# A change to a kernel

A Trainium2 kernel in Tile. Each change is traced through the code before it is run; then its result is given, and at the end why.

## The inputs

From the reference program:

~~~python
D_MODEL = 1024
BATCH = 1
SEQ = 1024
DEPTH = 1
HEAD_DIM = 64
A_Q_HEADS = 8
A_KV_HEADS = 2
B_HEADS = 8
D_MIX = (A_Q_HEADS + B_HEADS) * HEAD_DIM
A_Q_W = A_Q_HEADS * HEAD_DIM
A_KV_W = A_KV_HEADS * HEAD_DIM
B_W = B_HEADS * HEAD_DIM
D_IN = A_Q_W + 2 * A_KV_W + 3 * B_W
WINDOW = 128
BLOCK = 128
ROT_DIMS = HEAD_DIM // 4
ROPE_THETA = 500000.0
GRID_W = 64
NA_ROWS_MAX = 8
NA_COLS = 16
N_EXPERTS = 32
TOP_K = 4
D_FF = 1024
SWIGLU_LIMIT = 7.0
SWIGLU_ALPHA = 1.702
MOE_BLOCK = 128
EPS = 1e-5
NEG = -1e30
kernel_name = "hybrid_swa_natten_moe_adaln"
_first_inputs = setup_inputs
_narrow_inputs = setup_inputs
_drawn_inputs = setup_inputs
def setup_inputs(seed: int = 0) -> dict:
    key = jax.random.key(seed)
    ks = jax.random.split(key, 20)
    f32 = jnp.float32
    nrm = lambda k, shape, sc: jax.random.normal(k, shape, f32) * sc
    return {
        "x": nrm(ks[0], (BATCH, SEQ, D_MODEL), 1.0),
        "c": nrm(ks[1], (BATCH, D_MODEL), 1.0),
        "w_ada": nrm(ks[2], (DEPTH, D_MODEL, 6 * D_MODEL), D_MODEL ** -0.5),
        "b_ada": nrm(ks[3], (DEPTH, 6 * D_MODEL), 0.02),
        "w_in": nrm(ks[4], (DEPTH, D_MODEL, D_IN), D_MODEL ** -0.5),
        "sink": nrm(ks[5], (DEPTH, A_Q_HEADS), 1.0),
        "rpb": nrm(ks[6], (DEPTH, B_HEADS, 2 * NA_ROWS_MAX - 1, 2 * NA_COLS - 1), 0.5),
        "g_out_a": 1.0 + nrm(ks[7], (DEPTH, A_Q_W), 0.02),
        "g_out_b": 1.0 + nrm(ks[8], (DEPTH, B_W), 0.02),
        "w_out": nrm(ks[9], (DEPTH, D_MIX, D_MODEL), D_MIX ** -0.5),
        "w_router": nrm(ks[10], (DEPTH, D_MODEL, N_EXPERTS), D_MODEL ** -0.5),
        "b_router": nrm(ks[11], (DEPTH, N_EXPERTS), 0.01),
        "w_gate_up": nrm(ks[12], (DEPTH, N_EXPERTS, D_MODEL, 2 * D_FF), D_MODEL ** -0.5),
        "b_gate_up": nrm(ks[13], (DEPTH, N_EXPERTS, 2 * D_FF), 0.01),
        "w_down": nrm(ks[14], (DEPTH, N_EXPERTS, D_FF, D_MODEL), D_FF ** -0.5),
        "b_down": nrm(ks[15], (DEPTH, N_EXPERTS, D_MODEL), 0.01),
        "g_final": 1.0 + nrm(ks[16], (D_MODEL,), 0.02),
    }
def setup_inputs(seed=0):
    import zlib
    import numpy as np
    out = dict(_first_inputs(seed))
    spreads = {}
    factors = {}
    for name, (base, spread) in spreads.items():
        noise = np.random.default_rng([zlib.crc32(name.encode()), seed]).standard_normal(out[name].shape)
        drawn = base * np.exp(spread * noise) if base else spread * noise
        out[name] = __import__('jax').numpy.asarray(drawn.astype(out[name].dtype))
    for name, factor in factors.items():
        out[name] = (out[name] * factor).astype(out[name].dtype)
    return out
def setup_inputs(seed=0):
    out = dict(_narrow_inputs(seed))
    wider = {'sink': 6.69,
     'g_out_a': 3.14,
     'g_out_b': 3.15,
     'b_gate_up': 12.0,
     'b_down': 12.0,
     'g_final': 3.26}
    for name, times in wider.items():
        mean = out[name].mean()
        out[name] = (mean + times * (out[name] - mean)).astype(out[name].dtype)
    return out
def setup_inputs(seed=0):
    import zlib
    import numpy as np
    out = dict(_drawn_inputs(seed))
    spreads = {}
    factors = {}
    for name, (base, spread) in spreads.items():
        noise = np.random.default_rng([zlib.crc32(name.encode()), seed]).standard_normal(out[name].shape)
        drawn = base * np.exp(spread * noise) if base else spread * noise
        out[name] = __import__('jax').numpy.asarray(drawn.astype(out[name].dtype))
    for name, factor in factors.items():
        out[name] = (out[name] * factor).astype(out[name].dtype)
    return out
~~~

## The kernel

This version passes the check below. Parts that the changes do not touch are left out, as marked.

~~~python
import numpy as np
import concourse.bass as bass
from concourse import mybir
F32 = mybir.dt.float32
F32R = mybir.dt.float32r
I32 = mybir.dt.int32
U32 = mybir.dt.uint32
AF = mybir.ActivationFunctionType
ALU = mybir.AluOpType
AX = mybir.AxisListType
PSUM = bass.MemoryType.PSUM
DRAM = bass.MemoryType.DRAM
D = 1024
S = 1024
NT = 8
KD = 8
E = 32
FF = 1024
EPS = 1e-5
NEG = -1e30
LIM = 7.0
ALPHA = 1.702
PITCH = 1152
ROWS = PITCH + S
MAXITEMS = 64
# ... lines 26 to 32 stand in the diff
STEPS_AHEAD = [1, 2, 1, 1, 1, 1, 1, 1]
BEGUN = sum(STEPS_AHEAD)
def visits():
    v = []
    for r, cap in enumerate(PLAN):
        off = 0
        while off < cap:
            end = min(cap, off + 512) if r or off else AHEAD
            blocks = []
            while off < end:
                n = min(128, end - off)
                blocks.append((off, n))
# ... lines 45 to 57 stand in the diff
    for st in "HL":
        q = []
        for n, v in enumerate(vis):
            if v[0] == st:
                q += [(n, "g", f, kh) for f in range(4) for kh in range(NP)]
                if st == "H":
                    q += [(n, "d", c, kh) for c in range(2) for kh in range(NP)]
                else:
                    q += [(n, "d", c, kh) for hh in range(2) for c in range(2)
                          for kh in range(NP // 2 * hh, NP // 2 * (hh + 1))]
        streams.append(q)
    hq, lq = streams
    out, hq = hq[:ALONE], hq[ALONE:]
    moved = lambda p: 1.45 + (0.3 * len(vis[p[0]][2]) if p[1] == "d" else 0)
    rate = sum(moved(p) for p in hq + lq) / sum(cost(p) for p in hq + lq)
    i, j, ahead = 0, 0, 0.0
    while i < len(hq) or j < len(lq):
        heavy = j >= len(lq) or (i < len(hq) and ahead >= 0)
        p = hq[i] if heavy else lq[j]
        i, j = i + heavy, j + (not heavy)
        out.append(p)
        ahead += moved(p) - cost(p) * rate
    return out
def constants():
    c = {}
    c["ident"] = np.eye(128, dtype=np.float32)
    pos = np.arange(S, dtype=np.float32)
    inv = (np.float32(500000.0) ** (-np.arange(0, 16, 2, dtype=np.float32) / np.float32(16.0))).astype(np.float32)
    ang = (pos[:, None] * inv[None, :]).astype(np.float32)
    cos, sin = np.cos(ang).astype(np.float32), np.sin(ang).astype(np.float32)
    rope = np.concatenate([cos, cos, -sin, sin], axis=1).astype(np.float32)
    c["rope"] = np.ascontiguousarray(rope.reshape(NT, 128, 32).transpose(1, 0, 2))
    qi = np.arange(128)[:, None]
    kj = np.arange(384)[None, :]
    c["mask_a"] = np.where(np.abs(kj - 128 - qi) <= 128, 0.0, NEG).astype(np.float32)
    col = np.arange(64)
    cs = np.clip(col - 8, 0, 48)
    ok = (col[None, :] >= cs[:, None]) & (col[None, :] < cs[:, None] + 16)
    mc = np.where(ok, 0.0, -NEG).astype(np.float32)
    c["mask_c"] = np.concatenate([mc, mc], axis=0)
    m9 = np.zeros((128, 9, 64), np.float32)
    m9[:64, 8] = -NEG
    m9[64:, 0] = -NEG
    c["mask_i"] = m9
    c["lower"] = (np.arange(128)[:, None] < np.arange(128)[None, :]).astype(np.float32)
    c["iota_e"] = np.tile(np.arange(32, dtype=np.float32), (128, 1))
    c["iota_p"] = np.arange(128, dtype=np.float32)[:, None].copy()
    caps = np.array(PLAN, np.float32)
    c["caps"] = np.tile(caps, (128, 1)).astype(np.float32)
    dummy = np.zeros((E * PITCH, 2), np.int32)
    dummy[:, 0] = np.arange(E * PITCH) % PITCH
    c["lst0"] = dummy
    return c
class Kernel:
    def __init__(self, tc, nc, args, dbg=None):
        self.tc, self.nc = tc, nc
        self.dbg = dbg or {}
        self.__dict__.update(args)
        self.scat = []
        self.added = [[], []]
    def mm3(self, ps, lh, ll, rh, rl, start, stop):
        mm = self.nc.tensor.matmul
        mm(ps, lh, rh, start=start, stop=False)
        mm(ps, ll, rh, start=False, stop=False)
        mm(ps, lh, rl, start=False, stop=stop)
    def split(self, hi, lo, src, eng_lo=None):
        nc = self.nc
        nc.scalar.activation(hi, src, AF.Copy)
        (eng_lo or nc.vector).tensor_tensor(lo, src, hi.bitcast(F32), op=ALU.subtract)
    def run(self):
        tc, nc = self.tc, self.nc
        with tc.tile_pool(name="dr", bufs=1, space=DRAM) as dr, tc.tile_pool(name="cp", bufs=1) as cp:
            self.d_q = dr.tile([1024, S], F32, name="d_q")
            self.d_k = [dr.tile([512, S], F32, name=f"d_k{n}") for n in range(2)]
            self.d_v = [dr.tile([S, 512], F32, name=f"d_v{n}") for n in range(2)]
            self.d_b = dr.tile([120, 64 * 128], F32, name="d_b")
            self.d_mod = dr.tile([1, 4096], F32, name="d_mod")
            self.d_x2 = dr.tile([S, D], F32, name="d_x2")
            self.d_h2 = dr.tile([ROWS, D], F32, name="d_h2")
            self.d_y = [dr.tile([ROWS, 512], F32, name=f"d_y{c}") for c in range(2)]
# ... lines 138 to 156 left out
            self.oh = op.tile([128, KD, S], F32R, name="oh")
            self.ol = op.tile([128, KD, S], F32R, name="ol")
# ... lines 159 to 168 left out
    def proj_and_a(self):
        tc, nc = self.tc, self.nc
        V, A, P, T = nc.vector, nc.scalar, nc.gpsimd, nc.tensor
        with (
            tc.tile_pool(name="hp", bufs=1) as hp,
            tc.tile_pool(name="kp", bufs=1) as kp,
            tc.tile_pool(name="ps", bufs=2, space=PSUM) as ps,
        ):
            self.ps = ps
            hh = hp.tile([128, KD, S], F32R, name="hh")
            hl = hp.tile([128, KD, S], F32R, name="hl")
# ... lines 180 to 185 left out
            kh = kp.tile([128, 2, S], F32R, name="kh")
# ... lines 187 to 189 left out
            self.kA = (kh, kl, vh, vl)
            kts = []
            def k_turn(i):
                kt = kts[i]
                pt = ps.tile([128, 512], F32, name="pt", bufs=1)
                for g in range(2):
                    T.transpose(pt[:, g * 128:(g + 1) * 128],
                                kt[:, 2 * g:2 * g + 2, :].rearrange("p u d -> p (u d)"), self.idt)
                sl = slice(i * 128, (i + 1) * 128)
                self.split(kh[:, :, sl], kl[:, :, sl], pt[:, 0:256].rearrange("p (g t) -> p g t", g=2))
            def keys_values(i):
# ... lines 201 to 206 left out
                self.split(vh[:, i, :], vl[:, i, :], p[:, 128:256])
# ... lines 208 to 211 left out
            with tc.tile_pool(name="xp", bufs=1) as xp:
# ... lines 213 to 217 left out
                for z in "0,1,w0,w1,2,w2,3,w3,4,w4,5,w5,w6,w7,6,7".split(","):
                    if z[0] == "w":
                        n = int(z[1:])
                        c, kk = divmod(n, 2)
                        w = wts[n] = xp.tile([128, 4, 512], F32, name="wa", bufs=2)
                        nc.sync.dma_start(w, self.w_ada[0, kk * 512:(kk + 1) * 512, c * 512:(c + 1) * 512]
# ... lines 224 to 237 left out
                xT = xp.tile([128, KD, S], F32, name="xT")
                for i in range(NT):
# ... lines 240 to 245 left out
                    for m in range(2):
                        pt = ps.tile([128, 512], F32, name="psc")
                        for k in range(4):
                            T.transpose(pt[:, k * 128:(k + 1) * 128], junk[:, (4 * m + k) * 128:(4 * m + k + 1) * 128],
                                        self.idt)
                        A.activation(xT[:, 4 * m:4 * m + 4, i * 128:(i + 1) * 128],
                                     pt.rearrange("p (k t) -> p k t", k=4), AF.Copy)
                pc = ps.tile([128, 512], F32, name="pm", bufs=3)
                for c in range(4):
                    acc = xp.tile([128, 512], F32, name="acc", bufs=2)
                    for k in range(KD):
# ... lines 257 to 269 left out
                for t0, t1 in ((0, 128), (128, 256), (256, 512), (512, 768), (768, 1024)):
                    for k in range(KD):
# ... lines 272 to 279 left out
            with tc.tile_pool(name="pp", bufs=1, reuse_waits="tile") as pp:
# ... lines 281 to 300 left out
                sm[0] = self.scores_a(units[0], q.pop(0))
                for u in range(len(units)):
# ... lines 303 to 306 left out
                    if u + 1 < len(units):
                        sm[u + 1] = self.scores_a(units[u + 1], q.pop(u + 1))
# ... lines 309 to 312 left out
                    self.out_a(units[u], sm.pop(u))
                for _ in fill:
                    pass
    def fillers(self, ccol):
# ... lines 317 to 332 left out
        for m, (d, c0, sc) in enumerate(todo):
# ... lines 334 to 336 left out
            for f in range(2):
                for t in range(2):
                    p = ps.tile([128, 512], F32, name="pm", bufs=3)
                    fs, ts = slice(f * 128, f * 128 + 128), slice(t * 512, t * 512 + 512)
                    for k in range(KD):
# ... lines 342 to 358 left out
    def halves(self, p, sc=1.0):
        n = p.shape[1]
        hi, lo = [self.pp.tile([128, 512], F32R, name="sth", tag="st", bufs=2)[:, :n] for _ in range(2)]
        self.nc.scalar.activation(hi, p, AF.Copy, scale=sc)
        self.nc.vector.scalar_tensor_tensor(lo, p, sc, hi.bitcast(F32), op0=ALU.mult, op1=ALU.subtract)
        return hi.bitcast(F32), lo.bitcast(F32)
    def w_chunk(self, c0):
# ... lines 366 to 368 left out
        lo = pool.tile([128, KD, 256], F32R, name="wlo", bufs=bufs)
        hi = pool.tile([128, KD, 256], F32R, name="whi", bufs=bufs)
        for kk in range(2):
            ks = slice(4 * kk, 4 * kk + 4)
            raw = self.kp.tile([128, 4, 256], F32, name="wraw", bufs=2)
            self.loaded = nc.sync.dma_start(raw, self.w_in[0, kk * 512:(kk + 1) * 512, c0:c0 + 256]
                                            .rearrange("(k p) n -> p k n", p=128)).ins
            self.split(hi[:, ks, :], lo[:, ks, :], raw, nc.gpsimd if kk else nc.vector)
        return hi, lo
    def t_form(self, p, i, wh, wl, cs):
        sl = slice(i * 128, (i + 1) * 128)
        for k in range(KD):
            self.mm3(p, self.hh[:, k, sl], self.hl[:, k, sl], wh[:, k, cs], wl[:, k, cs], k == 0, k == KD - 1)
# ... lines 382 to 399 left out
    def q_turn(self, qs):
        nc, pp, ps = self.nc, self.pp, self.ps
        pt = ps.tile([128, 512], F32, name="pt", bufs=1)
        for m in range(2):
            nc.tensor.transpose(pt[:, m * 128:(m + 1) * 128], qs[:, 2 * m:2 * m + 2, :].rearrange("p u d -> p (u d)"),
                                self.idt)
        ptv = pt[:, 0:256].rearrange("p (m t) -> p m t", m=2)
# ... lines 407 to 412 left out
    def scores_a(self, unit, q):
        g, i = unit
        nc, pp, ps = self.nc, self.pp, self.ps
        V, A, T = nc.vector, nc.scalar, nc.tensor
        kh, kl, vh, vl = self.kA
# ... lines 418 to 425 left out
        for j in range(4):
            p = ps.tile([128, 512], F32, name="psc")
            qj = q[:, j // 2, j % 2, :]
            T.matmul(p[:, :w], qj, kh[:, g, ks], start=True, stop=False)
# ... lines 430 to 442 left out
    def out_a(self, unit, s):
        g, i = unit
        nc, pp, ps = self.nc, self.pp, self.ps
        A, T = nc.scalar, nc.tensor
        kh, kl, vh, vl = self.kA
# ... lines 448 to 452 left out
        def turn(n):
            pt = ps.tile([128, 512], F32, name="ptp", bufs=1)
            for j in range(4):
                T.transpose(pt[:, j * 128:(j + 1) * 128], s[:, j, n * 128:(n + 1) * 128], self.idt)
            th = pp.tile([128, 512], F32R, name="th", bufs=2)
            tl = pp.tile([128, 512], F32R, name="tl", bufs=2)
            self.split(th, tl, pt)
# ... lines 460 to 472 left out
    def ada_rest(self, ccol):
        nc, pp, ps = self.nc, self.pp, self.ps
        V = nc.vector
        for n in range(8):
            c0 = 2048 + 512 * n
            acc = pp.tile([128, 512], F32, name="aacc", bufs=1)
            for k in range(KD):
# ... lines 480 to 536 left out
    def attention_b(self, op):
        tc, nc = self.tc, self.nc
        V, A, P, T = nc.vector, nc.scalar, nc.gpsimd, nc.tensor
        with (
            tc.tile_pool(name="bp", bufs=2, reuse_waits="tile") as bp,
            tc.tile_pool(name="pb", bufs=2, space=PSUM, reuse_waits="tile") as pb,
        ):
# ... lines 544 to 557 left out
            def keys(h):
                kh = bp.tile([128, S], F32R, name="kBh")
                kl = bp.tile([128, S], F32R, name="kBl")
                for t, d in zip((kh, kl), self.d_k):
# ... lines 562 to 565 left out
                heads.setdefault(h, {}).update(q=q, kh=kh, kl=kl)
# ... lines 567 to 580 left out
            pt = pb.tile([128, 512], F32, name="ptb")
            T.transpose(pt[:, 0:8], gt, self.idt[:8, :8])
            V.tensor_copy(self.gc, pt[:, 0:8])
# ... lines 584 to 618 left out
            for u in range(-3, N):
# ... lines 620 to 623 left out
                while due and (u >= due[0][0] or u == N - 1):
                    _, k, i0 = due.pop(0)
                    self.pair_b(k, i0, o2[k], rx)
    def pair_b(self, k, i0, o, rx):
        nc = self.nc
        pt = self.pb.tile([128, 512], F32, name="ptb")
        for j in range(4):
            nc.tensor.transpose(pt[:, 128 * j:128 * j + 128], rx[i0 + j].rearrange("p u d -> p (u d)"), self.idt)
        ts = slice(128 * i0, 128 * i0 + 512)
        nc.vector.tensor_tensor(o[:, ts], o[:, ts], pt, op=ALU.mult)
# ... lines 634 to 637 left out
    def scores_b(self, h, i, hd):
        nc, bp, pb = self.nc, self.bp, self.pb
        V, A, T = nc.vector, nc.scalar, nc.tensor
        te = hd["te"]
        if i < 2:
            k0, w, b = 0, 512, te[:, 6 - 2 * i:14 - 2 * i, :]
        elif i < 6:
            k0, w, b = 128 * (i - 2), 576, hd["ti"]
        else:
            s0 = 2 if i == 6 else 0
            k0, w, b = 512, 512, te[:, s0:s0 + 8, :]
        bias = b.rearrange("p r c -> p (r c)")
        q, kh, kl = hd["q"], hd["kh"], hd["kl"]
# ... lines 651 to 653 left out
        for m in range(2):
            ks = slice(k0 + m * hw, k0 + m * hw + hw)
            T.matmul(p[:, m, :hw], q[:, ts], kh[:, ks], start=True, stop=False)
# ... lines 657 to 662 left out
        return dict(k0=k0, w=w, s=s, sm=sm)
# ... lines 664 to 667 left out
    def turn_b(self, x, rb):
        T, bp, pb = self.nc.tensor, self.bp, self.pb
        s = x["s"]
        pt = pb.tile([128, 512], F32, name="ptb")
        th = bp.tile([128, 5, 128], F32R, name="thB")
        tl = bp.tile([128, 5, 128], F32R, name="tlB")
        for n in range(4):
            T.transpose(pt[:, n * 128:(n + 1) * 128], s[:, n * 128:(n + 1) * 128], self.idt)
# ... lines 676 to 678 left out
        self.split(th[:, 0:4, :], tl[:, 0:4, :], pt.rearrange("p (n t) -> p n t", n=4))
        if x["w"] > 512:
            self.split(th[:64, 4, :], tl[:64, 4, :], o[:64, 128:256])
        x.update(o=o, th=th, tl=tl)
        self.nc.vector.reciprocal(rb, x["sm"][:, 2:3])
    def out_b(self, h, i, x, vh, vl, o2):
        nc = self.nc
        A = nc.scalar
        k0, w, o, th, tl = x["k0"], x["w"], x["o"], x["th"], x["tl"]
# ... lines 688 to 690 left out
        for n in range(nk):
            r = 64 if n == 4 else 128
            t0 = k0 // 128 + n
# ... lines 694 to 696 left out
    def out_proj(self):
        tc, nc = self.tc, self.nc
        V, A, P, T = nc.vector, nc.scalar, nc.gpsimd, nc.tensor
        idt, ones = self.idt, self.ones
        wp = tc.alloc_tile_pool(name="wo", bufs=1, reuse_waits="tile")
        wo = []
        for k in range(KD):
            raw = self.wor[k] if k < len(self.wor) else self.w_out_rows(k)
            hi = wp.tile([128, D], F32R, name=f"woh{k}")
            lo = wp.tile([128, D], F32R, name=f"wol{k}")
            self.split(hi, lo, raw, P if k % 3 == 2 else V)
            wo.append((hi, lo))
        self.ap.release()
        self.ep = tc.alloc_tile_pool(name="ep", bufs=1, side="right", reuse_waits="tile")
        with (
            tc.tile_pool(name="qp", bufs=1, side="right", reuse_waits="tile") as qp,
            tc.tile_pool(name="pq", bufs=1, space=PSUM, reuse_waits="tile") as pq,
        ):
# ... lines 715 to 720 left out
            wr = qp.tile([128, KD, 32], F32, name="wr")
# ... lines 722 to 739 left out
            ps2 = pq.tile([128, 512], F32, name="pt", bufs=1)
# ... lines 741 to 782 left out
        V, A, P = nc.vector, nc.scalar, nc.gpsimd
# ... lines 784 to 794 left out
        (V if m else P).tensor_tensor(xt, xt, ya, op=ALU.add)
# ... lines 796 to 798 left out
        V, A = nc.vector, nc.scalar
# ... lines 800 to 809 left out
    def turn_h(self, x, **_):
        nc, ya = self.nc, x["ya"]
        x["ht"] = self.qp.tile([128, KD, 128], F32, name="ht", bufs=1)
        for m in range(2):
            pt = self.pq.tile([128, 512], F32, name="pt", bufs=1)
            for k in range(4):
                nc.tensor.transpose(pt[:, k * 128:(k + 1) * 128], ya[:, (4 * m + k) * 128:(4 * m + k + 1) * 128],
                                    self.idt)
            nc.scalar.activation(x["ht"][:, 4 * m:4 * m + 4, :], pt.rearrange("p (k t) -> p k t", k=4), AF.Copy)
    def logits(self, x, wr, br, **_):
        nc = self.nc
        pr = x["pr"] = self.pq.tile([128, 512], F32, name="pr", bufs=3)
        for k in range(KD):
# ... lines 823 to 825 left out
    def top(self, x, ie, **_):
        nc, qp, pr, i = self.nc, self.qp, x["pr"], x["i"]
        V, A, P, T = nc.vector, nc.scalar, nc.gpsimd, nc.tensor
# ... lines 829 to 849 left out
    def places(self, x, macc, gd, lo32, ie, ip, **_):
        nc, qp, pr, w, oh, mk, i = self.nc, self.qp, x["pr"], x["w"], x["oh"], x["mk"], x["i"]
        V, P, T = nc.vector, nc.gpsimd, nc.tensor
# ... lines 853 to 855 left out
        V.tensor_tensor(macc, macc, mk, op=ALU.add)
# ... lines 857 to 892 left out
    def lead(self, macc, ie, oh, e):
        nc, ep = self.nc, self.ep
        V, T, P = nc.vector, nc.tensor, nc.gpsimd
# ... lines 896 to 911 left out
        raw = ep.tile([128, 4, 512], F32, name="wr0")
        self.weights(raw, reg, "g", 0, 0)
# ... lines 914 to 924 left out
        self.led = dict(reg=reg, raw=raw, ls=ls, xg=xg, bt=self.bias_rows(reg))
# ... lines 926 to 929 left out
    def weights(self, t, e, kind, c, kh):
        nc = self.nc
        rows = slice(128 * KP * kh, 128 * KP * kh + 512)
# ... lines 933 to 940 left out
    def rank(self, qp, pq, macc, ie, ip, cap, oh, e):
        nc = self.nc
        V, A, P, T = nc.vector, nc.scalar, nc.gpsimd, nc.tensor
# ... lines 944 to 957 left out
        V.tensor_scalar(w[:32, 3, :], ie[:32], col[:, 2:3], None, op0=ALU.is_equal)
        V.tensor_copy(col[:, 3:4], pc[:32, 32:33])
        T.matmul(pc[:, 64:96], ip[:32].to_broadcast([32, 128]), w[:32, 3, :], start=True, stop=True)
        V.tensor_copy(self.ord_i, pc[0:1, 64:96])
        T.matmul(pc[:, 96:128], col[:, 3:4].to_broadcast([32, 128]), w[:32, 3, :], start=True, stop=True)
        order, cnt = w[:, 4, :], w[:, 5, :]
        V.tensor_copy(w[:, 4:6, :], pc[:, 64:128].rearrange("p (a e) -> p a e", a=2))
        if "ord" in self.dbg:
            nc.sync.dma_start(self.dbg["ord"], w[:, 4:6, :])
        V.tensor_tensor(w[:, 6, :], cnt, cap, op=ALU.subtract)
        th = qp.tile([128, 8], F32, name="thr")
        V.tensor_scalar(th, ie[:, 0:8], 128.0, None, op0=ALU.mult)
        g8 = qp.tile([128, 32, 8], F32, name="g8")
        V.tensor_tensor(g8, w[:, 6, :, None].to_broadcast([128, 32, 8]), th[:, None, :].to_broadcast([128, 32, 8]),
                        op=ALU.is_gt)
        nb = w[:, 7, :]
        V.tensor_reduce(nb, g8, axis=AX.X, op=ALU.add)
        V.tensor_reduce(th[:, 0:1], nb, axis=AX.X, op=ALU.add)
        V.tensor_copy(self.n_i, th[0:1, 0:1])
        T.transpose(pc[:32, 128:256], nb, self.idt)
        nbt = qp.tile([32, 128], F32, name="nbt")
        V.tensor_copy(nbt, pc[:32, 128:256])
        tri = qp.tile([32, 32], F32, name="tri")
        V.tensor_scalar(tri, ie[:32], ip[:32], None, op0=ALU.is_gt)
        T.matmul(pc[:, 256:288], nbt, tri, start=True, stop=True)
        st = w[:, 8, :]
        V.tensor_copy(st, pc[:, 256:288])
        V.tensor_tensor(w[:, 9, :], st, nb, op=ALU.add)
        V.tensor_scalar(w[:, 9, :], w[:, 9, :], ip, None, op0=ALU.is_gt)
        V.tensor_scalar(w[:, 10, :], st, ip, None, op0=ALU.is_le)
        V.tensor_tensor(w[:, 9, :], w[:, 9, :], w[:, 10, :], op=ALU.mult)
        it = qp.tile([128, 2], F32, name="itf")
        V.tensor_tensor(w[:, 10, :], w[:, 9, :], order, op=ALU.mult)
        V.tensor_reduce(it[:, 0:1], w[:, 10, :], axis=AX.X, op=ALU.add)
        V.tensor_scalar(w[:, 11, :], st, ip, None, op0=ALU.subtract)
        V.scalar_tensor_tensor(w[:, 11, :], w[:, 11, :], -128.0, cap, op0=ALU.mult, op1=ALU.add)
        V.tensor_tensor(w[:, 11, :], w[:, 11, :], w[:, 9, :], op=ALU.mult)
        V.tensor_reduce(it[:, 1:2], w[:, 11, :], axis=AX.X, op=ALU.add)
        V.tensor_copy(self.iti, it)
    def experts(self):
        tc, nc = self.tc, self.nc
        V, A, P, T = nc.vector, nc.scalar, nc.gpsimd, nc.tensor
        RAW, HOT, LOOK = 4, 6, 5
        vis = visits()
        seq = merged(vis)
        M = len(seq)
        nxt, prev = {}, {}
        for st in "HL":
            mine = [n for n, v in enumerate(vis) if v[0] == st]
            for x, y in zip(mine, mine[1:]):
                nxt[x], prev[y] = y, x
        regs, raw, cooked, lists, blk, biases, late = {}, {}, {}, {}, {}, {}, []
        xs, hs, accs = {}, {}, {}
        self.pe_time = 0.0
        led = self.led
        regs[0] = led["reg"]
        assert seq[0] == (0, "g", 0, 0)
        lv = self.d_l.rearrange("(e s) t -> e s t", e=E)
        wp = tc.alloc_tile_pool(name="wp", bufs=1, reuse_waits="tile")
        ph = tc.alloc_tile_pool(name="ph", bufs=1, space=PSUM, side="right", reuse_waits="tile")
        no_mates = lambda: [([], []), ([], [])]
        pos = {p: m for m, p in enumerate(seq)}
        self.held = [[-4, self.ep, 0], [-3, wp, 1], [-2, None, 2], [-1, None, 3]]
        def reg(n):
            if n not in regs:
                r = vis[n][1]
                regs[n] = nc.sync.value_load(self.ord_i[0:1, r:r + 1], min_val=0, max_val=E - 1)
            return regs[n]
        def load(m):
            n, kind, c, kh = seq[m]
            if kh % (NP // 2):
                return
            held = self.held if m >= ALONE else self.held[:2]
            slot = min(held, key=lambda x: x[0])
            slot[0] = pos[n, kind, c, kh + NP // 2 - 1]
            if m == 0:
                t = led["raw"]
            else:
                t = (slot[1] or lp).tile([128, 4, 512], F32, name="wr%d" % slot[2])
                self.weights(t, reg(n), kind, c, kh)
# ... lines 1038 to 1043 stand in the diff
            A.activation(hi, w, AF.Copy)
            for eng, cs in ((V, slice(0, 352)), (P, slice(352, 512))):
                eng.tensor_tensor(lo[:, :, cs], w[:, :, cs], hi[:, :, cs].bitcast(F32), op=ALU.subtract)
            cooked[m] = (hi, lo)
        def get_lists(n):
            st, r, blocks = vis[n]
            e = reg(n)
# ... lines 1051 to 1057 stand in the diff
        def get_bias(n):
            st = vis[n][0]
            if span(vis[n]):
                bt = led["bt"] if n == 0 else self.bias_rows(reg(n))
                pt = scratch(n == 0)
                T.transpose(pt[:, 0:16], bt, self.idt[:16, :16])
                bias = wp.tile([128, 16], F32, name="biasC", bufs=2)
                V.tensor_copy(bias[:, 0:8], pt[:, 0:8])
                V.tensor_scalar(bias[:, 8:16], pt[:, 8:16], 1.0, None, op0=ALU.add)
                biases[n] = bias
                return
            bias = lp.tile([128, 2048], F32, name="bias" + st)
            nc.sync.dma_start(bias[0:1, :], self.b_gate_up[0][bass.ds(reg(n), 1), :])
            P.partition_broadcast(bias, bias[0:1, :])
            biases[n] = bias
        def get_rows(n, j):
            st, r, blocks = vis[n]
            off, nt = blocks[j]
            ls = lists[n][j]
            xg = self.ep.tile([128, D], F32, name="xg", bufs=2)
            P.indirect_dma_start(out=xg[:nt], out_offset=None, in_=self.d_h2,
                                 in_offset=bass.IndirectOffsetOnAxis(ap=ls[:nt, 0:1], axis=0))
            blk.setdefault(n, []).append(dict(n=n, j=j, nt=nt, ls=ls, xg=xg))
        def scratch(early=False):
            if early:
                return ph.tile([128, 512], F32, name="accH", bufs=4)
            return pw.tile([128, 512], F32, name="pt", bufs=2)
        def turn(src, dst, nt, k0, early=False):
            n = src.shape[1] // 128
            hi, lo = dst
            step = 512 // nt
            for m in range(0, n, step):
                c = min(step, n - m)
                pt = scratch(early)
# ... lines 1092 to 1099 stand in the diff
                t = wp.tile([128, 8192], F32R, name=name + st)
            else:
# ... lines 1102 to 1107 stand in the diff
                            w[:, 1, :, o - blocks[0][0]:o - blocks[0][0] + nt]) for o, nt in blocks]
            full = sum(b[1] > 64 for b in blocks) * 128
            w = t[:, 0:2 * KD * full].rearrange("p (u k t) -> p u k t", u=2, k=KD) if full else None
            for o, nt in blocks:
                if nt > 64:
                    out.append((None, w[:, 0, :, at:at + nt], w[:, 1, :, at:at + nt]))
                    at += 128
                else:
                    q = t[:, 2 * KD * full:2 * KD * full + 2 * KD * nt].rearrange("p (k t) -> p k t", k=KD)
                    out.append((q, q[:, :, 0:nt], q[:, :, nt:2 * nt]))
            return w, out
        def xform(b):
            n, j = b["n"], b["j"]
            if j == 0:
                xs[n] = parts("x", n)
            turn(b["xg"][:b["nt"]], xs[n][1][j][1:], b["nt"], 0, n == 0)
        def glu_w(n, f, j, pg, pu):
            sp = span(vis[n])
            if f == j == 0:
                hs[n] = parts("h", n)
            kk = 2 * f + j
            bc = biases[n]
            g = wp.tile([128, 512], F32, name="t", bufs=3)[:, :sp]
            a = wp.tile([128, 512], F32, name="sg", bufs=2)[:, :sp]
            u = wp.tile([128, 512], F32, name="t", bufs=3)[:, :sp]
            V.tensor_scalar(g, pg[:, :sp], bc[:, kk:kk + 1], LIM, op0=ALU.add, op1=ALU.min)
            A.activation(a, g, AF.Sigmoid, scale=ALPHA)
            V.tensor_scalar(u, pu[:, :sp], bc[:, 8 + kk:9 + kk], LIM + 1.0, op0=ALU.add, op1=ALU.min)
            V.tensor_tensor(a, a, g, op=ALU.mult)
            V.scalar_tensor_tensor(a, u, 1.0 - LIM, a, op0=ALU.max, op1=ALU.mult)
            w, blocks = hs[n]
            full = sum(b[1] for b in vis[n][2] if b[1] > 64)
            self.split(w[:, 0, kk, :full], w[:, 1, kk, :full], a[:, :full])
            if full < sp:
                _, hi, lo = blocks[-1]
                self.split(hi[:, kk, :], lo[:, kk, :], a[:, full:])
        def glu(b, p, f):
            nt = b["nt"]
            if len(late) == 4:
                settle(*late[0][1:3])
            t = wp.tile([128, 512], F32, name="t", bufs=3)[:nt]
# ... lines 1149 to 1158 stand in the diff
            V.tensor_tensor(a, a, t[:, 0:256], op=ALU.mult)
            V.scalar_tensor_tensor(a, t[:, 256:512], 1.0, a, op0=ALU.add, op1=ALU.mult)
            if f == b["j"] == 0:
                hs[b["n"]] = parts("h", b["n"])
            late.append((self.pe_time + 8.0, b, f, a))
        def settle(b=None, f=-1):
            for x in list(late):
                if x[0] <= self.pe_time or (x[1] is b and x[2] <= f):
                    late.remove(x)
                    turn(x[3], hs[x[1]["n"]][1][x[1]["j"]][1:], x[1]["nt"], 2 * x[2])
        def leave(b, p, c):
            nt = b["nt"]
# ... lines 1171 to 1180 stand in the diff
            mine, before = b["mates"][c]
            others = [o for o in self.added[c] if o not in mine]
            before += others
            for o in mine:
                tc.declare_no_dep(s.ins, o.ins, reason="other rows")
            for o in before:
                tc.add_manual_dep(s.ins, o.ins.name, mybir.DependencyInfo(
                    mybir.DependencyClass.Sync, mybir.DependencyReason.DATA), reason="accumulation")
            mine.append(s)
            self.added[c] = [o for o in self.added[c] if o in mine] + [s]
        def mm(m):
            n, kind, c, kh = seq[m]
            st = vis[n][0]
            hi, lo = cooked.pop(m)
            mm = T.matmul
            def bank():
                if st == "H":
                    return ph.tile([128, 512], F32, name="accH", bufs=4)
                return pw.tile([128, 512], F32, name="accL", bufs=2)
            if kind == "g" and span(vis[n]):
                sp = span(vis[n])
                x = xs[n][0]
                if kh == 0:
                    accs[n] = [bank() for _ in range(4)]
                for j in range(2):
                    for u in range(2):
                        ws = slice(256 * u + 128 * j, 256 * u + 128 * j + 128)
                        p = accs[n][2 * j + u][:, :sp]
                        for k in range(KP):
                            kk = KP * kh + k
                            mm(p, hi[:, k, ws], x[:, 0, kk, :], start=kk == 0, stop=False)
                            mm(p, hi[:, k, ws], x[:, 1, kk, :], start=False, stop=False)
                            mm(p, lo[:, k, ws], x[:, 0, kk, :], start=False, stop=kk == 7)
                    if kh == NP - 1:
                        glu_w(n, c, j, accs[n][2 * j], accs[n][2 * j + 1])
                self.pe_time += pe_cost(vis[n], "g")
                settle()
                return
            for b in blk[n]:
                nt = b["nt"]
                if kind == "d":
                    settle(b, (KP * kh + KP - 1) // 2)
                if kh == 0:
                    b["p", kind, c] = bank()
                p = b["p", kind, c]
                w, lh, ll = (xs if kind == "g" else hs)[n][1][b["j"]]
                if nt > 64:
# ... lines 1228 to 1233 stand in the diff
                        if kk < 7:
                            mm(p[:2 * nt], w[:, kk, :], hi[:, k, :], start=kk == 0, stop=False)
# ... lines 1236 to 1242 stand in the diff
        first = [min(n for n, v in enumerate(vis) if v[0] == st) for st in "HL"]
        todo = {}
        blk[0] = [dict(n=0, j=j, nt=128, ls=led["ls"][j], xg=led["xg"][j], mates=no_mates()) for j in range(AHEAD // 128)]
        for b in blk[0]:
            xform(b)
            b["mates"] = blk[0][0]["mates"]
        get_bias(0)
        nl = 0
        while nl < 2 * NP // 2:
            load(nl)
            nl += 1
        for m in range(LOOK):
            cook(m)
            if m % 2:
                load(nl)
                nl += 2
        for m in range(M):
            if m == BEGUN:
                lp = tc.alloc_tile_pool(name="lp", bufs=1, side="right", reuse_waits="tile")
                pw = tc.alloc_tile_pool(name="pw", bufs=1, space=PSUM, reuse_waits="tile")
                while nl < m + RAW * NP // 2:
                    load(nl)
                    nl += 1
                n = first[1]
                get_lists(n)
                for j in range(len(vis[n][2])):
                    get_rows(n, j)
                    xform(blk[n][j])
                get_bias(n)
                mates = no_mates()
                for b in blk[n]:
                    b["mates"] = mates
                for n in first:
                    get_lists(nxt[n])
            n, kind, c, kh = seq[m]
            if m + LOOK < M:
                cook(m + LOOK)
            mm(m)
            if m < BEGUN:
                if (m + LOOK) % 2 and nl < ALONE:
                    load(nl)
                    nl += 2
                yield
            elif nl < M:
                load(nl)
                nl += 1
            if n in nxt:
                q = nxt[n]
                nb = len(vis[q][2])
                at = todo.setdefault(n, 0)
                if kind == "g" and c == 3 and kh == NP - 2:
                    if q in nxt:
                        get_lists(nxt[q])
                    get_rows(q, 0)
                if kind == "d":
                    if at < nb:
                        if at + 1 < nb:
                            get_rows(q, at + 1)
                        xform(blk[q][at])
                    if at == 0:
                        get_bias(q)
                    if at == 2 * NP - 1:
                        mates = no_mates()
                        for b in blk[q]:
                            b["mates"] = mates
                    todo[n] = at + 1
        for p in (pw, lp, ph, wp):
            p.release()
    def rest(self):
        tc, nc = self.tc, self.nc
        V, A, P, T = nc.vector, nc.scalar, nc.gpsimd, nc.tensor
        with (
            tc.tile_pool(name="rp", bufs=1) as rp,
            tc.tile_pool(name="pr", bufs=1, space=PSUM) as pr,
        ):
            end = nc.values_load(self.n_i[0:1, 0:1], min_val=0, max_val=MAXITEMS)
            nc.sync.dma_start(self.d_it, self.iti)
            with tc.For_i(0, end, 1) as i:
                it = rp.tile([1, 2], I32, name="it")
                nc.sync.dma_start(it, self.d_it[bass.ds(i, 1), :])
# ... lines 1323 to 1334 left out
                def transposed(src):
                    t = rp.tile([128, KD, 128], F32, name="t", bufs=2)
                    for m in range(2):
                        pt = pr.tile([128, 512], F32, name="pt", bufs=2)
                        for k in range(4):
                            T.transpose(pt[:, k * 128:(k + 1) * 128], src[:, (4 * m + k) * 128:(4 * m + k + 1) * 128],
                                        self.idt)
                        V.tensor_copy(t[:, 4 * m:4 * m + 4, :], pt.rearrange("p (k t) -> p k t", k=4))
                    return t
                xt = transposed(x)
                for f in range(4):
                    w = rp.tile([128, KD, 512], F32, name="w", bufs=2)
# ... lines 1347 to 1352 left out
                    for k in range(KD):
                        T.matmul(p, xt[:, k, :], w[:, k, :], start=k == 0, stop=k == KD - 1)
# ... lines 1355 to 1365 left out
                for c in range(2):
                    w = rp.tile([128, KD, 512], F32, name="w", bufs=2)
# ... lines 1368 to 1370 left out
                    for k in range(KD):
                        T.matmul(p, ht[:, k, :], w[:, k, :], start=k == 0, stop=k == KD - 1)
# ... lines 1373 to 1389 left out
        V, A, P = nc.vector, nc.scalar, nc.gpsimd
# ... lines 1391 to 1424 left out
~~~

## The check

Each version is built for the chip and then run in the instruction-level simulator with its race detector on. The run must end, and the outputs must be finite and agree with the reference within bounds. A version can fail by a data race, a semaphore race, a deadlock, NaN or inf, wrong values, a read of memory that it has not written, or a refusal by the build. The simulator fills memory that was never written with NaN and refuses most reads of bytes that still belong to an earlier tile. Tile gives a tile its slot at its first write; tiles of one tag take their slots in the order in which the code first writes them, while other ready work may be reordered; a deadlock over slots is found when the kernel is built.

## Change 1, to the kernel above

~~~diff
--- before.py
+++ after.py
@@ -26,7 +26,7 @@
 STEPS = 25
 KP = 2
 NP = 8 // KP
-PLAN = [576, 464, 448, 320, 288, 256, 256, 256, 192, 192] + [128] * 8 + [64] * 14
+PLAN = [576, 464, 448, 320, 288, 256, 256, 256, 192, 192] + [128] * 8 + [64] * 7 + [32] * 7
 LEAD = 4
 AHEAD = 256
 ALONE = 16
@@ -45,13 +45,19 @@
                 off += n
             v.append(("H" if len(blocks) > 1 else "L", r, blocks))
     return v
+def plain(v):
+    return v[2][-1][1] <= 32 and len(v[2]) == 1
 def span(v):
     n = sum(b[1] for b in v[2])
     return n if n >= 256 else 0
+def groups(nt):
+    return (0,) if nt > 64 else (0, 64) if nt > 32 else (0, 32, 64, 96)
+def block_cost(nt):
+    return KP * (0.65 if nt > 64 else 0.44 if nt > 32 else 0.25)
 def pe_cost(v, kind):
     if kind == "g" and span(v):
         return 12 * KP * max(span(v), 256) / 2400
-    return sum((0.65 if b[1] > 64 else 0.44) * KP for b in v[2]) + 0.12 * len(v[2])
+    return sum(block_cost(b[1]) for b in v[2]) + 0.12 * len(v[2])
 def merged(vis):
     cost = lambda p: pe_cost(vis[p[0]], p[1])
     streams = []
@@ -1038,6 +1044,9 @@
             for q in range(NP // 2):
                 raw[n, kind, c, kh + q] = t[:, KP * q:KP * (q + 1), :]
         def cook(m):
+            if plain(vis[seq[m][0]]):
+                cooked[m] = (raw.pop(seq[m]), None)
+                return
             lo = wp.tile([128, KP, 512], F32R, name="wl", bufs=HOT)
             hi = wp.tile([128, KP, 512], F32R, name="wh", bufs=HOT)
             w = raw.pop(seq[m])
@@ -1051,7 +1060,7 @@
             ls = []
             for off, nt in blocks:
                 t = wp.tile([128, 2], I32, name="ls" + st, bufs=12 if st == "H" else 8)
-                for p0 in (0, nt) if nt <= 64 else (0,):
+                for p0 in groups(nt):
                     nc.sync.dma_start(t[p0:p0 + nt], lv[bass.ds(e, 1), off:off + nt, :].rearrange("a s t -> (a s) t"))
                 ls.append(t)
             lists[n] = ls
@@ -1092,8 +1101,11 @@
                 for k in range(c):
                     T.transpose(pt[:, k * nt:(k + 1) * nt], src[:, (m + k) * 128:(m + k + 1) * 128],
                                 self.idt[:nt, :nt])
-                self.split(hi[:, k0 + m:k0 + m + c, :], lo[:, k0 + m:k0 + m + c, :],
-                           pt[:, :c * nt].rearrange("p (k t) -> p k t", k=c))
+                pt = pt[:, :c * nt].rearrange("p (k t) -> p k t", k=c)
+                if lo is None:
+                    V.tensor_copy(hi[:, k0 + m:k0 + m + c, :], pt)
+                else:
+                    self.split(hi[:, k0 + m:k0 + m + c, :], lo[:, k0 + m:k0 + m + c, :], pt)
         def parts(name, n):
             st, r, blocks = vis[n]
             if st == "H":
@@ -1102,6 +1114,9 @@
                 t = lp.tile([128, 2048], F32R, name=name + st)
             sp = span(vis[n])
             out, at = [], 0
+            if plain(vis[n]):
+                w = t.bitcast(F32)[:, 0:KD * 32].rearrange("p (k t) -> p k t", k=KD)
+                return w, [(w, w, None)]
             if sp and name == "x":
                 w = t[:, 0:2 * KD * sp].rearrange("p (u k t) -> p u k t", u=2, k=KD)
                 return w, [(None, w[:, 0, :, o - blocks[0][0]:o - blocks[0][0] + nt],
@@ -1149,10 +1164,10 @@
             a = wp.tile([128, 256], F32, name="a", bufs=4)[:nt]
             bv = biases[b["n"]].rearrange("p (u n) -> p u n", u=2)[:, :, 256 * f:256 * f + 256]
             t2 = t.rearrange("p (u n) -> p u n", u=2)
-            o = nt if nt <= 64 else 0
+            *more, o = groups(nt)
             V.tensor_tensor(t2, p[o:o + nt].rearrange("p (u n) -> p u n", u=2), bv[o:o + nt], op=ALU.add)
-            if o:
-                V.tensor_tensor(t, p[0:nt], t, op=ALU.add)
+            for o in more:
+                V.tensor_tensor(t, p[o:o + nt], t, op=ALU.add)
             V.tensor_scalar(t[:, 0:256], t[:, 0:256], LIM, None, op0=ALU.min)
             V.tensor_scalar(t[:, 256:512], t[:, 256:512], LIM, -LIM, op0=ALU.min, op1=ALU.max)
             A.activation(a, t[:, 0:256], AF.Sigmoid, scale=ALPHA)
@@ -1171,10 +1186,10 @@
             yt = lp.tile([128, 512], F32, name="y", bufs=3)
             y = yt[:nt]
             g = b["ls"].bitcast(F32)[:, 1:2]
-            o = nt if nt <= 64 else 0
+            *more, o = groups(nt)
             A.activation(y, p[o:o + nt], AF.Copy, scale=g[o:o + nt])
-            if o:
-                V.scalar_tensor_tensor(y, p[0:nt], g[0:nt], y, op0=ALU.mult, op1=ALU.add)
+            for o in more:
+                V.scalar_tensor_tensor(y, p[o:o + nt], g[o:o + nt], y, op0=ALU.mult, op1=ALU.add)
             s = P.indirect_dma_start(
                 out=self.d_y[c], out_offset=bass.IndirectOffsetOnAxis(ap=b["ls"][:nt, 0:1], axis=0),
                 in_=y, in_offset=None, compute_op=ALU.add)
@@ -1228,6 +1243,11 @@
                     for k in range(KP):
                         kk = KP * kh + k
                         self.mm3(p[:nt], lh[:, kk, :], ll[:, kk, :], hi[:, k, :], lo[:, k, :], kk == 0, kk == 7)
+                elif plain(vis[n]):
+                    for k in range(KP):
+                        kk = KP * kh + k
+                        o = 32 * (kk % 4)
+                        mm(p[o:o + nt], w[:, kk, :], hi[:, k, :], start=kk < 4, stop=kk >= 4)
                 else:
                     for k in range(KP):
                         kk = KP * kh + k
@@ -1236,7 +1256,7 @@
                         mm(p[:nt], lh[:, kk, :], lo[:, k, :], start=False, stop=False)
                         if kk == 7:
                             mm(p[:2 * nt], w[:, kk, :], hi[:, k, :], start=False, stop=True)
-                self.pe_time += (0.65 if nt > 64 else 0.44) * KP
+                self.pe_time += block_cost(nt)
                 settle()
                 if kh == NP - 1:
                     (glu if kind == "g" else leave)(b, p, c)
~~~

### Trace

1. The hunks, in the diff's order.
- `PLAN`: the last seven 64-row entries become 32; length stays 32.
- `plain`, `groups`, `block_cost`: new helpers on visit or block size. `pe_cost` uses `block_cost`.
- `cook`: a plain visit puts the raw tile (tags `wr0`..`wr3`) itself in `cooked`, with `None` for lo.
- `get_lists`: copies the list to the partitions of `groups(nt)` in tag `lsH` or `lsL`.
- `turn`: one VectorE copy out of PSUM when lo is `None`.
- `parts`: a plain visit gets an fp32 view [128, 8, 32] of `xL` or `hL`.
- `glu`, `leave`: PSUM is read at every offset of `groups(nt)`.
- `mm`: a plain branch writes four 32-partition groups of `accL`; `pe_time` is charged by `block_cost`.

2. The plan, unrolled. r=0: `end` is AHEAD=256, giving 128, 128; then 320, giving 128, 128, 64. r=1 (464): 128, 128, 128, 80. r=2 (448): three of 128 and one 64. r=3 (320): 128, 128, 64. r=4 (288): `end = min(288, 512)`, and `n = min(128, end - off)` gives 128, 128, 32. r=5..7: 128, 128. r=8, 9 (192): 128, 64. Then eight single 128s, seven single 64s, seven single 32s. So 32-row blocks occur in two kinds of visit: the seven single ones, and the tail of r=4. Is that tail plain? `v[2][-1][1] <= 32` holds, but `len(v[2]) == 1` does not (3 blocks), so `plain` is false. `groups(32)` asks only for nt and returns (0, 32, 64, 96) in both cases.

3. List tile for the r=4 tail: `for p0 in groups(nt)` writes t[0:32], t[32:64], t[64:96], t[96:128]. Every group of `ls` is filled, so `g[96:128]` is a written scalar. This side is closed by that loop.

4. Gate phase of r=4. `span` is 288, so `kind == "g" and span(vis[n])` takes the wide branch and `glu_w`; `glu` is never called for it. In `glu_w`, full = 256 and the remaining 32 columns go by `self.split(hi[:, kk, :], lo[:, kk, :], a[:, full:])`. `parts("h", n)` has full = 256 and q at columns 4096..4607 with [128, 8, 64]; hi and lo are both present. Nothing wrong in this phase.

5. Down phase of r=4, block j=2, nt=32. At kh=0, `b["p", kind, c] = bank()` makes a fresh `accH` tile [128, 512]. `nt > 64` is false; `plain(vis[n])` is false; the else branch runs. For kk=0: `mm(p[:2 * nt], w[:, kk, :], hi[:, k, :], start=kk == 0` writes p[0:64], where w holds 32 hi columns and 32 lo columns; then `mm(p[:nt], lh[:, kk, :], lo[:, k, :]` writes p[0:32]. Middle trip kk=3: the same partitions. Last trip kk=7: p[0:32], then p[0:64] with stop. No trip names a partition above 63.

6. What does `leave` read from it? At kh=3, `*more, o = groups(nt)` gives more = [0, 32, 64] and o = 96. The first instruction is `A.activation(y, p[o:o + nt], AF.Copy, scale=g[o:o + nt])`, a read of p[96:128]. The later loop reads p[0:32], p[32:64] and p[64:96]. Only 0:64 was written in this tile. Before the change o was nt = 32, which read p[32:64] and p[0:32], exactly the written rows.

7. Could the hardware's quadrant behaviour fill those rows? The Trainium skill's PSUM page says a matmul write acts on the quadrants its output covers; M=64 covers quadrants 0 and 1 only, and even on inactive partitions of a written quadrant data stays untouched. Partitions 96..127 are quadrant 3. `accH` has 4 banks turned over by earlier 128-row blocks, so the bytes there are an earlier tile's, and the check refuses such a read. The block is in the static unrolled plan, so it is met on every schedule and with any data.

8. The plain `mm` branch: kk = 0..3 write o = 0, 32, 64, 96 with start true; kk = 4..7 add on the same offsets with start false. Each `first_mm` clears bits only in its own bank × quadrant, so kk=1 does not disturb the sum at 0. All four groups are written before `glu` or `leave` reads them, after kh=3. Both operands are fp32: `t.bitcast(F32)` and the raw F32 tile. The single-block visits are sound here.

9. Plain `turn`: src [32, 1024], step = 16, c = 8, pt[:, :256], one copy to hi. From `settle`, src is 256 wide, c = 2 and k0 = 2f, at most 6, so it lands within KD = 8. `xs[n][1][j][1:]` is (w, None), which matches `lo is None`. Written before it is read.

10. Raw slot life: does reading raw in `mm` instead of five steps earlier in `cook` set up a cycle? `load` picks `min(held, key=...)` and, in the plain tail, the replacing tile may now be emitted before the last matmul on the old one. That matmul's own operand is already loaded, so the replacement waits forwards for it. Other work on the sync engine, such as bias loads, might sit behind the waiting load, but ready work may be reordered past it, and the printed lines form no certain cycle. This stays a smaller risk.

11. `glu` for plain: the first add reads p[96:128] with `bv[96:128]`, filled by `partition_broadcast`; then three adds with one PSUM operand each. Starts at 0, 32, 64 and 96 with 32 rows stay inside one quadrant. `leave` likewise uses g at all four copies. Legal, with all bytes written.

12. Weighing. The certain fault is the mismatch in r=4: `groups` keys on nt ≤ 32 while the four-group matmul keys on `plain`. The read of p[96:128] of an `accH` tile written only in rows 0:64 should be refused as unwritten or foreign bytes, ahead of any comparison of outputs. The slot cycle of step 10 would be met earlier, at build, but is only possible. The forecast is a read of memory the tile never wrote.

Verdict before the run: it reads memory that it has not written, or goes out of bounds (chance of passing: 3 in 100).

### Result

The version read memory that it had not written, or went out of bounds.

~~~text
RuntimeError: Attempt to read data for psum tensor accH_19707 (id: 892) accessed memory that's potentially conflicting with
  - accH_18780 (line 1213, 
~~~

## Trying a fix

Steps 5 and 6 of the trace found it. `accH_19707` is the tile being read, and `accH_18780`, made at line 1213 by `bank`, is the other tenant; the message is cut after that. For the 32-row tail of r=4, `groups` must follow the matmul branch through `plain`, not nt alone.

~~~diff
--- before.py
+++ after.py
@@ -51,6 +51,6 @@
     n = sum(b[1] for b in v[2])
     return n if n >= 256 else 0
-def groups(nt):
-    return (0,) if nt > 64 else (0, 64) if nt > 32 else (0, 32, 64, 96)
+def groups(v, nt):
+    return (0,) if nt > 64 else (0, 32, 64, 96) if plain(v) else (0, nt)
 def block_cost(nt):
     return KP * (0.65 if nt > 64 else 0.44 if nt > 32 else 0.25)
@@ -1061,5 +1061,5 @@
             for off, nt in blocks:
                 t = wp.tile([128, 2], I32, name="ls" + st, bufs=12 if st == "H" else 8)
-                for p0 in groups(nt):
+                for p0 in groups(vis[n], nt):
                     nc.sync.dma_start(t[p0:p0 + nt], lv[bass.ds(e, 1), off:off + nt, :].rearrange("a s t -> (a s) t"))
                 ls.append(t)
@@ -1165,5 +1165,5 @@
             bv = biases[b["n"]].rearrange("p (u n) -> p u n", u=2)[:, :, 256 * f:256 * f + 256]
             t2 = t.rearrange("p (u n) -> p u n", u=2)
-            *more, o = groups(nt)
+            *more, o = groups(vis[b["n"]], nt)
             V.tensor_tensor(t2, p[o:o + nt].rearrange("p (u n) -> p u n", u=2), bv[o:o + nt], op=ALU.add)
             for o in more:
@@ -1187,5 +1187,5 @@
             y = yt[:nt]
             g = b["ls"].bitcast(F32)[:, 1:2]
-            *more, o = groups(nt)
+            *more, o = groups(vis[b["n"]], nt)
             A.activation(y, p[o:o + nt], AF.Copy, scale=g[o:o + nt])
             for o in more:
~~~

The r=4 tail now gets (0, 32), so `leave` reads p[32:64] and then p[0:32], the rows its matmuls write, and the list copies match. Lone 32-row visits keep four groups. No tile or count is added. `block_cost` still undercharges this tail, which only shapes the order. The remaining risk is a fault that the first one hid: the plain matmuls at offset 96 or the single-product sums. The trace found each sound or unlikely to fail. Chance of passing: 85 in 100.

The patched version passed the check.

The run confirms that reading at the offsets the matmuls wrote clears the refusal with outputs in bounds; the patched version was not run on a chip. The patch cures this fault, adds no ordering and keeps the four-group form of the lone 32-row visits. Left to mend: `block_cost` charges the r=4 tail 0.25 where its branch was charged 0.44, and `leave` pairs `g` at 32 and 64 with `y` at 0.

## Why change 1 failed

The deciding rule is the check's stated refusal of bytes that still belong to an earlier tile; the row ranges come from the code. Before the change, `o = nt if nt <= 64 else 0` tied the readers to the `p[:2 * nt]` layout for any short block, lone or tail. A chip would be harmed as well: by the Trainium skill's PSUM page a matmul leaves the quadrants that it does not write alone, so stale sums, scaled by the gate, would enter `y`.

The trace in hindsight. Steps 5 and 6 decided it, and step 2's split of 288 into 128, 128, 32 recounts correctly. Step 11's "Legal" passes over a page: in `leave`, `scalar_tensor_tensor` takes `g[o:o + nt]` starting at 32 and 64 beside `y` starting at 0, both in SBUF, and the Trainium skill's VectorE page says the compiler back end refuses differing start partitions, pointer scalar included. The patched version still has this for plain visits and passed, so the check did not apply that refusal. Step 10 left a slot cycle open as a smaller risk; the patched version keeps the raw-tile handling and passed, so the build found no such cycle in it.

To carry over. When a change adds a second accumulation layout, check that the writer and every reader choose it by the same condition, and try a short tail block inside a multi-block visit as well as the single-block case.
